# Transformer blocks with windowed attention, convolution mixing and feed-forward layers

A Trainium2 kernel in raw Bass, and a series of changes to it. Each change is traced through the code, then its result is given.

The kernel runs several attention, convolution and feed-forward stages over 512 tokens, with the weights and many of the activations split into a rounded `hi` part and a `lo` remainder for the TensorE products. `Plan` writes one list of jobs, and each engine's program walks that list and carries out its own share of every job. Weight units after the first three are fetched by SP into three slots: ScalarE writes `w_hi[s]`, and VectorE (`split_v`) or GpSimd (`split_g`) writes the remainder `w_lo[s]`. A `Signal` records the count at which each event will be complete, and the engines wait for these counts on semaphores. Dense results go to PSUM banks and are evacuated into `x`, a ring of five `z` buffers or `conv_c`, until a last norm scales the output.

## The inputs

The reference program's inputs, by name, type and shape:

~~~text
x: float32 [1, 512, 1024]
norm_mix: float32 [1, 1024]
w_in: float32 [1, 1024, 4352]
b_gate: float32 [1, 2048]
sink: float32 [1, 8]
rpb: float32 [1, 8, 15, 31]
w_proj_a: float32 [1, 512, 1024]
w_proj_b: float32 [1, 512, 1024]
w_out: float32 [1, 1024, 1024]
norm_mlp: float32 [1, 1024]
w_up: float32 [1, 1024, 4096]
w_down: float32 [1, 4096, 1024]
norm_final: float32 [1024]
ffn1_norm_2: float32 [2, 1024]
ffn1_wg_2: float32 [2, 1024, 2816]
ffn1_wu_2: float32 [2, 1024, 2816]
ffn1_wd_2: float32 [2, 2816, 1024]
mix_norm_2: float32 [2, 1024]
w_in_2: float32 [2, 1024, 2304]
conv_w_2: float32 [2, 3, 512]
attn_sink_2: float32 [2, 8]
w_out_2: float32 [2, 1024, 1024]
ffn2_norm_2: float32 [2, 1024]
ffn2_wg_2: float32 [2, 1024, 2816]
ffn2_wu_2: float32 [2, 1024, 2816]
ffn2_wd_2: float32 [2, 2816, 1024]
final_norm_2: float32 [1024]
~~~

## The kernel

This version passes the check below. Parts that the changes do not touch are left out, as marked.

~~~python
from contextlib import ExitStack
from dataclasses import dataclass
import numpy as np
from concourse import mybir
F32 = mybir.dt.float32
F32R = mybir.dt.float32r
ALU = mybir.AluOpType
ACT = mybir.ActivationFunctionType
AX_X = mybir.AxisListType.X
P = 128
TOKENS = 512
D_MODEL = 1024
HEAD = 64
HEADS = 8
KV_HEADS = 2
GROUP = HEADS // KV_HEADS
BLOCK = 128
BLOCKS = TOKENS // BLOCK
KT = D_MODEL // P
FF_CHUNK = 8
FF_RING = FF_CHUNK + 2
FF1_TILES = 4096 // P
FF2_TILES = 2816 // P
LAYERS_2 = 2
EPS = 1e-6
SCALE = HEAD ** -0.5
MASKED = 1e30
UNIT = KT * P
UNITS_HELD = 3
Z_RING = 5
WARMING = 11
GRID_W = 64
GRID_R = TOKENS // GRID_W
WIN_W = 16
BLOCK_C = BLOCK // GRID_R
SPAN_C = 2 * BLOCK_C
REL_C = 31
REL_PAD = (BLOCK_C - 1 + SPAN_C) * GRID_R
REL_ROWS = GRID_R * HEADS
FINAL = 8
HALF_BLOCK = BLOCK // 2
WINDOW_1 = [(max(0, i - 1) * BLOCK, (min(BLOCKS, i + 2) - max(0, i - 1)) * BLOCK) for i in range(BLOCKS)]
WINDOW_2 = [(max(0, i - 1) * BLOCK, (i + 1 - max(0, i - 1)) * BLOCK) for i in range(BLOCKS)]
WINDOW_B = [(0, BLOCK + HALF_BLOCK)] + [(i * BLOCK - HALF_BLOCK, 2 * BLOCK) for i in (1, 2)] + \
           [((BLOCKS - 1) * BLOCK - HALF_BLOCK, BLOCK + HALF_BLOCK)]
CHUNKS_V = [(j * BLOCK, BLOCK) for j in range(BLOCKS)]
CHUNKS_VB = [(0, HALF_BLOCK)] + [(j * BLOCK - HALF_BLOCK, BLOCK) for j in range(1, BLOCKS)] + \
            [(TOKENS - HALF_BLOCK, HALF_BLOCK)]
def whole_chunks(windows):
    return [[(s // BLOCK + c, c * BLOCK, BLOCK) for c in range(n // BLOCK)] for s, n in windows]
KEYS = {"a": WINDOW_1, "b": WINDOW_B, "c0": WINDOW_2, "c1": WINDOW_2}
CHUNKS = {"a": whole_chunks(WINDOW_1), "c0": whole_chunks(WINDOW_2), "c1": whole_chunks(WINDOW_2),
          "b": [[(i, 0, CHUNKS_VB[i][1]), (i + 1, CHUNKS_VB[i][1], CHUNKS_VB[i + 1][1])] for i in range(BLOCKS)]}
SINK = {"a": 0, "b": None, "c0": 1, "c1": 2}
EXP_SCALE = {"a": SCALE, "b": 1.0, "c0": SCALE, "c1": SCALE}
BUFFERS = {"a": 1, "b": 1, "c0": 2, "c1": 2}
MIX_NORM = {"a": 0, "c0": 3, "c1": 6}
GAIN = {0: 0, 1: 1, 3: 4, 4: 5, 5: 6, 6: 7, 7: 8}
class Signal:
    def __init__(self, handle, step=1):
        self.s, self.step, self.value, self.at = handle, step, 0, {}
    def will(self, key):
        assert key not in self.at, key
        self.value += self.step
        self.at[key] = self.value
    def __getitem__(self, key):
        return self.at[key]
class Once:
    def __init__(self, engine):
        self.e, self.had = engine, {}
    def wait_ge(self, semaphore, value):
        if value > self.had.get(semaphore.name, 0):
            self.had[semaphore.name] = value
            self.e.wait_ge(semaphore, value)
@dataclass
class Result:
    unit: int
    k_tiles: int
    columns: int
    source: tuple
    bank: int
    bank_before: int | None
    x_before: int | None = None
class Plan:
    SIGNALS = {
        "fetch": (), "split_first": ("first_hi", "first_lo"), "split_v": ("w_hi", "w_lo_v"), "split_g": ("w_hi", "w_lo_g"), "k_step": (), "k_last": (),
        "h_tile": ("h_hi", "h_lo"), "gain_product": ("gain_product",),
        "square_first": ("squared",), "square_zero": ("squared", "square_sum"), "square": ("squared", "square_sum"), "square_last": ("squared",),
        "scaled_first": ("scaled_squared",), "scaled": ("scaled_squared", "scaled_sum"),
        "norm": ("norm_summed", "rooted", "rms_inv"),
        "norm_twice": ("norm_summed", "scaled_summed", "mean_part", "mean_mixed", "rooted", "rms_inv"),
        "norm_first": ("first_rooted", "rms_first"), "rescale": ("rescaled",),
        "stack": ("stacked_hi",), "stack_lo": ("stacked_lo",), "v_evac": (), "v_turn": ("turned", "v_copied"),
        "project": ("project_hi",), "project_lo": ("project_lo",),
        "gate": ("gated",), "merge_a": (), "merge_b": ("merged", "mg_hi", "mg_lo"), "residual": (),
        "relu": ("positive_squared", "act_hi", "act_lo"), "silu": ("silued",), "product": ("product", "act_hi", "act_lo"),
        "conv_c": (), "conv_h": ("conv_u",), "conv_own": ("conv_own",), "conv_earlier": ("conv_back_1", "conv_back_2"),
        "conv_b": ("conv_out",), "conv_hi": ("project_hi",), "conv_lo": ("project_lo",), "pad_conv": ("conv_padded",),
        "score": ("scored", "biased"), "mask_bias": ("bias_half", "bias_masked"), "softmax": ("row_max", "sink_max", "neg_max", "sink_shift"),
        "exps": ("exped",), "turn": ("turned", "turn_copied"), "multiply": ("multiplied",),
        "normalise": ("row_total", "row_inv", "normalised"), "turn_out": ("turned", "y_hi"), "y_lo": ("y_lo",),
# ... lines 102 to 104 left out
    OF_SINKS = ("sink_max", "sink_shift", "row_total")
    def __init__(self, signals, units):
        self.sig, self.units, self.jobs = signals, units, []
        self.results, self.z_uses, self.banks = [], [], {}
        self.split_job, self.lo_by, self.unit_result = "split_v", {}, {}
        self.hidden, self.hidden_until = {}, []
        self.turns, self.values, self.scores, self.groups, self.chunks = [], [], [], {}, {}
        self.slot, self.beside = 0, []
        self.current, self.ready_results, self.pending_norm = 0, [], None
        self.h_last, self.x_result, self.phase_result = {}, {}, {}
    def add(self, job, key=(), r=None, z=None):
        self.jobs.append((job, key, r, z))
        for name in self.SIGNALS[job]:
            if name not in self.OF_SINKS or SINK[key[0]] is not None:
                self.sig[name].will(key)
        if r is not None and job not in ("k_step", "k_last"):
            self.sig["evacuated"].will(r)
    def value(self, name, key):
        return self.sig[name].s, self.sig[name].at[key]
    def later(self, slots, job, *key):
        self.beside.append((self.slot + slots, job, key))
        self.beside.sort(key=lambda step: step[0])
    def next_slot(self):
        while self.beside and self.beside[0][0] <= self.slot:
            self.run(*self.beside.pop(0)[1:])
        self.slot += 1
    def finish_beside(self):
        while self.beside:
            self.run(*self.beside.pop(0)[1:])
# ... lines 134 to 155 left out
            self.add("softmax", (name, i, g))
            self.later(2, "exps", name, i, g)
        elif job == "multiply" and key[2:] == (1, len(CHUNKS[key[0]][key[1]]) - 1):
            self.add("normalise", key[:2])
        elif job == "turn_out":
            self.later(1, "y_lo", *key)
        elif job == "conv_hi":
            self.later(2, "conv_lo", *key)
    def z(self, name, key):
        self.z_uses.append((name, key))
        return len(self.z_uses) - 1
    def z_free(self, j):
        name, key = self.z_uses[j - Z_RING]
        return self.value(name, key)
    def split(self, u):
        self.lo_by[u] = "w_lo_g" if self.split_job == "split_g" else "w_lo_v"
        self.add(self.split_job, u)
    def next_unit(self, r, slots=1):
        u = self.current
        self.unit_result[u] = r
        self.current += 1
        if u + UNITS_HELD < len(self.units):
            self.add("fetch", u + UNITS_HELD)
            self.later(slots, "split", u + UNITS_HELD)
    def result(self, unit, k_tiles, columns, source, bank=None):
        r = len(self.results)
        if bank is None:
            bank = (r if r < UNITS_HELD else r - 1) % 3
        self.results.append(Result(unit, k_tiles, columns, source, bank, self.banks.get(bank)))
        self.banks[bank] = r
        return r
    def steps(self, r, ks, slots=True):
        for k in ks:
            last = k == self.results[r].k_tiles - 1
            self.add("k_last" if last else "k_step", k, r)
            if last:
                self.sig["mm_done"].will(r)
            elif slots:
                self.next_slot()
    def dense(self, k_tiles, columns, source, closes_unit=True, bank=None):
        r = self.result(self.current, k_tiles, columns, source, bank)
        self.steps(r, range(k_tiles))
        if closes_unit:
            self.next_unit(r)
        self.next_slot()
        return r
# ... lines 202 to 249 left out
    def square(self, s, m):
        if m == 0:
            self.add("square_first", (s, m))
        else:
            self.add("square" if s > 0 else "square_zero", (s, m), None, self.z("square_sum", (s, m)))
    def norm_tile(self, s, m):
        self.add("h_tile", (s, m))
        self.square(s, m)
        if s == 2:
            if m == 0:
                self.add("scaled_first", (s, m))
            else:
                self.add("scaled", (s, m), None, self.z("scaled_sum", (s, m)))
    def output_norm_tile(self, m):
        if m < KT - 1:
            self.square(FINAL, m)
        else:
            self.add("square_last", (FINAL, m), None, self.z("norm_summed", FINAL))
        if m == KT - 2:
            self.add("warm_root")
    def stack(self, s, what):
        r = self.dense_h(s)
        self.add("stack", (s, what), r, self.z("stacked_lo", (s, what)))
        self.later(2, "stack_lo", s, what)
    def project_v(self, s, t, first):
        r = self.dense_h(s)
        starts = range(0, len(CHUNKS_V if t is None else CHUNKS_VB), 4)
        self.add("v_evac", (s, t), r, self.z("turned", (s, t, starts[-1])))
        for n, c in enumerate(starts):
            self.later(first + 2 * n, "v_turn", s, t, c)
    def project(self, s, what, t):
        r = self.dense_h(s)
        self.add("project", (what, t), r, self.z("project_lo", (what, t)))
        self.later(2, "project_lo", what, t)
    def qkv_gqa(self, s, after_v):
        self.stack(s, "k")
        self.project_v(s, None, after_v)
        for t in range(4):
            self.stack(s, t)
# ... lines 289 to 300 left out
    def out_projection(self, source, s):
        for m in range(KT):
            self.residual(m, self.dense(KT, 0, source))
            self.norm_tile(s, m)
    def residual(self, m, r):
        self.add("residual", m, r)
        self.results[r].x_before = self.x_result.get(m)
        self.x_result[m] = r
# ... lines 309 to 398 left out
    def hidden_free(self, key):
        s, t = key
        place = self.hidden[key]
        return self.phase_result[s] if t < FF_RING else self.hidden_until[place - FF_RING]
# ... lines 403 to 415 left out
def half(n):
    return slice(HEAD * n, HEAD * n + HEAD)
def block(i):
    return slice(i * BLOCK, (i + 1) * BLOCK)
def by_column(ap):
    return ap.rearrange("p (r c) -> p c r", r=GRID_R)
def column_major(ap):
    return ap.rearrange("p (c r) -> p c r", r=GRID_R)
def place(name, h):
    return h if name == "b" else 2 * (h % GROUP) + h // GROUP
def value_head(name, h):
    return h if name == "b" else h // GROUP
def two_blocks(nc, dram, out):
    stack = ExitStack()
    with stack:
        def sbuf(name, shape, dt=F32, on=stack):
            return on.enter_context(nc.sbuf_tensor(name, shape, dt))
        def signal(name, step=1):
            return Signal(stack.enter_context(nc.semaphore(name)), step)
# ... lines 435 to 502 left out
            conv_c = sbuf("conv_c", [P, TOKENS], F32, on)
            conv_y = sbuf("conv_y", [P, TOKENS], F32, on)
            conv_u = sbuf("conv_u", [P, TOKENS + 2], F32, on)
            dist_2 = sbuf("dist_2", [P, 2 * BLOCK], F32, on)
        bank = [stack.enter_context(nc.psum_tensor(f"bank{i}", [P, TOKENS], F32)) for i in range(8)]
        dense_bank, score_bank, turn_bank, value_bank = bank[0:4], bank[3:5], bank[5:7], bank[7]
        names = dict.fromkeys(name for of in Plan.SIGNALS.values() for name in of)
        signals = {name: signal(name) for name in [*names, "mm_done", "evacuated", "ones_set", "eps_set", "rel_cleared", "spread", "rms_spread", "output_done"]}
        landed = [signal(f"w_landed{i}", 16) for i in range(UNITS_HELD)]
        first_landed = [signal(f"first_landed{q}", 16) for q in range(KT)]
        x_landed = [signal(f"x_landed{m}", 16) for m in range(KT)]
        x_back = [signal(f"x_back{m}", 16) for m in range(KT)]
        in_landed = {name: signal(f"{name}_landed", 16) for name in
                     ("gains", "identity", "dist_1", "sinks", "gate_bias", "conv_w", "dist_2", "rel", "bias")}
        signals["rel_kept"] = signal("rel_kept", 16)
        out_stored = signal("out_stored", 16)
        units = plan_units(dram)
        plan = Plan(signals, units)
        jobs = plan.all()
        done = plan.value
        signals["rel_kept"].will(())
        queries = {"a": qa, "c0": q2, "c1": q2}
        keys_hi = {"a": ka_hi, "c0": k2_hi, "c1": k2_hi}
        keys_lo = {"a": ka_lo, "c0": k2_lo, "c1": k2_lo}
        values = {"a": va, "b": vb, "c0": v2, "c1": v2}
        probs_of = {1: probs_1, 2: probs_2}
        turned_of = {1: probs_t1, 2: probs_t2}
        out_q_of = {1: out_q1, 2: out_q2}
        y_hi_of = {"a": qa[:, 0:4, :], "b": qb_hi[:, :, :], "c0": q2[:, 0:4, :], "c1": q2[:, 0:4, :]}
        y_lo_of = {"a": qa[:, 4:8, :], "b": qb_lo[:, :, :], "c0": q2[:, 4:8, :], "c1": q2[:, 4:8, :]}
        name_of = {0: "a", 3: "c0", 6: "c1"}
# ... lines 534 to 548 left out
        def product_pairs(name, h):
            if name == "b":
                t, at = h // 2, half(h % 2)
                return [(qs[at, t, :], ks[at, t, :]) for qs, ks in ((qb_hi, kb_hi), (qb_hi, kb_lo), (qb_lo, kb_hi))]
            kv = h // GROUP
            return [(queries[name][:, h, :], keys_hi[name][:, kv, :]), (queries[name][:, h, :], keys_lo[name][:, kv, :])]
        def scores_need(name, h):
            return ("project_lo", ("qb", h // 2)) if name == "b" else ("stacked_lo", (MIX_NORM[name], h % GROUP))
        def values_need(name):
            return ("v_copied", (0, 3, 4)) if name == "b" else ("v_copied", (MIX_NORM[name], None, 0))
# ... lines 559 to 563 left out
        def turn_freed(n):
            job, key = plan.turns[n]
            if job == "norm_twice":
                return done("mean_mixed", key)
            return done({"v_turn": "v_copied", "turn": "turn_copied", "turn_out": "y_lo"}[job], key)
        def score_free(n):
            if n < 2:
                return done("evacuated", UNITS_HELD)
            return done("biased", plan.scores[n - 2])
        def stats(t, i, g):
            return t[:, i % 2, 4 * g:4 * g + 4]
        def by_place(t, name, i, g):
            first, step = place(name, 4 * g), place(name, 4 * g + 1) - place(name, 4 * g)
            return t[:, i % 2, first:first + 3 * step + 1:step]
        def x_is(s, m):
            if s == 0:
                return x_landed[m].s, 16
            return done("evacuated", x_of[s, m])
# ... lines 582 to 596 left out
        def project_parts(key):
            what, t = key
            if what == "qb":
                return qb_hi[:, t, :], qb_lo[:, t, :]
            if what == "kb":
                return kb_hi[:, t, :], kb_lo[:, t, :]
            return cv_hi[:, t, :], cv_lo[:, t, :]
        def first_part(q):
            return slice(P * q, P * q + P)
        def gate_buffer(n):
            return (gates_a if n < KT else gates_b)[:, n % 2, :]
        def h_gain(s, m):
            return gain_product[:, m:m + 1] if s == 2 else gains[:, GAIN[s], m:m + 1]
        def tensor_program(engine):
# ... lines 611 to 614 left out
            for job, key, r, zs in jobs:
# ... lines 616 to 691 left out
                elif job in ("norm", "norm_twice"):
# ... lines 693 to 697 left out
                    pe.wait_ge(*done("square_sum", (s, KT - 1)))
                    engine.matmul(value_bank[:, :], ones[:, :], square_sum[:, :], start=True, stop=True).then_inc(signals["norm_summed"].s, 1)
                    if job == "norm_twice":
                        at = turn_at[job, s]
# ... lines 702 to 704 left out
                elif job == "output":
                    pe.wait_ge(*done(*plan.values[-1]))
                    pe.wait_ge(*done("square_sum", (FINAL, KT - 2)))
                    for b in range(BLOCKS):
                        engine.matmul(value_bank[:, b:b + 1], square_sum[:, block(b)], ones[:, 0:1], start=b == 0, stop=False, skip_group_check=True)
                    pe.wait_ge(*done("squared", (FINAL, KT - 1)))
                    for b in range(BLOCKS):
                        summed = engine.matmul(value_bank[:, b:b + 1], z[zs[0] % Z_RING][:, block(b)], ones[:, 0:1], start=False, stop=True, skip_group_check=True)
# ... lines 713 to 719 left out
        for job, key, r, zs in jobs:
            if job == "v_evac":
                v_result[key], v_buffer[key] = r, zs
        def scalar_program(engine):
            act = Once(engine)
            act.wait_ge(signals["eps_set"].s, 1)
            engine.activation(root_ready[:, :], eps_col[:, :], ACT.Copy)
            def buffer(j):
                if j >= Z_RING:
                    act.wait_ge(*plan.z_free(j))
                return z[j % Z_RING][:, :]
            def square(key, to, m, event, scale=1.0):
                act.wait_ge(*x_is(*key))
                engine.activation(to, x[:, m, :], ACT.Square, scale=scale).then_inc(event.s, 1)
            for job, key, r, zs in jobs:
                if job == "split_first":
                    act.wait_ge(first_landed[key].s, 16)
                    engine.activation(all_hi[:, :, first_part(key)], all_raw[:, :, first_part(key)], ACT.Copy).then_inc(signals["first_hi"].s, 1)
                elif job in ("split_v", "split_g"):
                    u = key
                    s, width = u % UNITS_HELD, units[u][1]
                    act.wait_ge(landed[s].s, 16 * (u // UNITS_HELD))
                    act.wait_ge(*done("mm_done", plan.unit_result[u - UNITS_HELD]))
                    engine.activation(w_hi[s][:, 0:width], w_raw[s][:, 0:width], ACT.Copy).then_inc(signals["w_hi"].s, 1)
                elif job == "h_tile":
                    s, m = key
                    act.wait_ge(*x_is(s, m))
                    act.wait_ge(in_landed["gains"].s, 16)
                    if s > 0:
                        act.wait_ge(*done("mm_done", h_until[s]))
                    if s == 2:
                        act.wait_ge(*done("gain_product", ()))
                    engine.activation(h_hi[:, m, :], x[:, m, :], ACT.Copy, scale=h_gain(s, m)).then_inc(signals["h_hi"].s, 1)
                elif job == "square_first":
                    s, m = key
                    if s > 0:
                        act.wait_ge(*done("norm_summed", s - 1))
                    square(key, square_sum[:, :], m, signals["squared"])
                elif job in ("square", "square_zero", "square_last"):
                    square(key, buffer(zs), key[1], signals["squared"])
                elif job == "scaled_first":
                    square(key, scaled_sum[:, :], key[1], signals["scaled_squared"], gains[:, 2, key[1]:key[1] + 1])
                elif job == "scaled":
                    square(key, buffer(zs), key[1], signals["scaled_squared"], gains[:, 2, key[1]:key[1] + 1])
                elif job == "norm":
                    act.wait_ge(*done("norm_summed", key))
                    act.wait_ge(signals["eps_set"].s, 1)
                    engine.activation(buffer(zs), value_bank[:, :], ACT.Sqrt, bias=eps_col[:, :], scale=1 / D_MODEL).then_inc(signals["rooted"].s, 1)
                elif job == "norm_twice":
                    act.wait_ge(*done("mean_mixed", key))
                    engine.activation(buffer(zs[1]), z[zs[0] % Z_RING][:, :], ACT.Sqrt, bias=0.0, scale=1.0).then_inc(signals["rooted"].s, 1)
                elif job == "norm_first":
                    engine.activation(buffer(zs), value_bank[:, :], ACT.Sqrt, bias=eps_col[:, :], scale=1 / D_MODEL).then_inc(signals["first_rooted"].s, 1)
                elif job == "stack":
                    act.wait_ge(*done("evacuated", r))
# ... lines 775 to 794 left out
                elif job == "project":
                    act.wait_ge(*done("evacuated", r))
                    engine.activation(project_parts(key)[0], z[zs % Z_RING][:, :], ACT.Copy).then_inc(signals["project_hi"].s, 1)
                elif job == "conv_hi":
                    act.wait_ge(*done("conv_out", key))
                    engine.activation(cv_hi[:, key[1], :], z[conv_buffer[key] % Z_RING][:, :], ACT.Copy).then_inc(signals["project_hi"].s, 1)
                elif job == "conv_own":
                    layer, f = key
                    act.wait_ge(*done("conv_u", key))
                    act.wait_ge(in_landed["conv_w"].s, 16)
                    if f > 0:
                        act.wait_ge(*done("conv_out", (layer, f - 1)))
                    engine.activation(conv_y[:, :], conv_u[:, 2:TOKENS + 2], ACT.Copy, scale=conv_w[:, layer, f, 2:3]).then_inc(signals["conv_own"].s, 1)
                elif job == "gate":
                    n = key
                    act.wait_ge(*done("evacuated", r))
                    act.wait_ge(in_landed["gate_bias"].s, 16)
                    if n in (0, 1):
                        act.wait_ge(*done("turned", ("a", BLOCKS - 1)))
                        act.wait_ge(*done("y_lo", ("a", BLOCKS - 1)))
                    elif n in (KT, KT + 1):
                        act.wait_ge(*done("y_lo", ("b", BLOCKS - 1)))
                    else:
                        act.wait_ge(*done("evacuated", merge_result[n - 2]))
                    engine.activation(gate_buffer(n), z[zs % Z_RING][:, :], ACT.Sigmoid, bias=gate_bias[:, n:n + 1]).then_inc(signals["gated"].s, 1)
                elif job == "merge_b":
                    act.wait_ge(*done("merged", key))
                    engine.activation(mg_hi[:, key, :], z[zs % Z_RING][:, :], ACT.Copy).then_inc(signals["mg_hi"].s, 1)
                elif job == "relu":
                    place_ = plan.hidden[key] % FF_RING
# ... lines 825 to 828 left out
                    act.wait_ge(*done("positive_squared", key))
                    act.wait_ge(*done("mm_done", plan.hidden_free(key)))
                    engine.activation(act_hi[:, place_, :], squared, ACT.Copy).then_inc(signals["act_hi"].s, 1)
                elif job == "silu":
                    act.wait_ge(*done("evacuated", r))
                    act.wait_ge(*plan.z_free(zs[1]))
                    engine.activation(z[zs[1] % Z_RING][:, :], z[zs[0] % Z_RING][:, :], ACT.Silu).then_inc(signals["silued"].s, 1)
                elif job == "product":
                    act.wait_ge(*done("product", key))
                    act.wait_ge(*done("mm_done", plan.hidden_free(key)))
                    engine.activation(act_hi[:, plan.hidden[key] % FF_RING, :], z[zs[1] % Z_RING][:, :], ACT.Copy).then_inc(signals["act_hi"].s, 1)
                elif job == "exps":
                    name, i, g = key
# ... lines 842 to 851 left out
                        act.wait_ge(*done("sink_shift", key))
                        exps = engine.activation(by_place(sink_exp, name, i, g), stats(sink_shift, i, g), ACT.Exp)
                    exps.then_inc(signals["exped"].s, 1)
                elif job == "turn":
                    name, i, g, c = key
                    rows, at, n = CHUNKS[name][i][c][2], turn_at[job, key], chunk_at[key]
                    act.wait_ge(*done("turned", key))
                    if n >= 2:
                        act.wait_ge(*done("multiplied", plan.chunks[BUFFERS[name]][n - 2]))
                    engine.activation(turned_of[BUFFERS[name]][0:rows, n % 2, :], turn_bank[at % 2][0:rows, :], ACT.Copy).then_inc(signals["turn_copied"].s, 1)
                elif job == "turn_out":
                    name, i = key
                    act.wait_ge(*done("turned", key))
                    engine.activation(y_hi_of[name][:, :, block(i)], turn_bank[turn_at[job, key] % 2][:, :].rearrange("p (t n) -> p t n", t=4),
                                      ACT.Copy).then_inc(signals["y_hi"].s, 1)
                elif job == "warm_root":
                    act.wait_ge(signals["eps_set"].s, 1)
                    engine.activation(root_ready[:, :], eps_col[:, :], ACT.Sqrt)
                elif job == "output":
                    act.wait_ge(*done("norm_summed", FINAL))
                    engine.activation(token_root[:, :], value_bank[:, 0:BLOCKS], ACT.Sqrt, bias=eps_col[:, :], scale=1 / D_MODEL).then_inc(signals["rooted"].s, 1)
        h_until, conv_buffer, merge_result = {}, {}, {}
        for s in range(1, FINAL):
            h_until[s] = plan.h_last[s - 1]
        for job, key, r, zs in jobs:
            if job == "conv_b":
                conv_buffer[key] = zs
            elif job == "merge_a":
                merge_result[key] = r
            elif job == "merge_b":
                merge_result[KT + key] = r
        def stats_before(name, i):
            if i >= 2:
                return name, i - 2
            return {"a": None, "b": ("a", i + 2), "c0": ("b", i + 2), "c1": ("c0", i + 2)}[name]
        def vector_program(engine):
            v = Once(engine)
            engine.memset(ones[:, :], 1.0).then_inc(signals["ones_set"].s, 1)
            engine.memset(eps_col[:, :], EPS).then_inc(signals["eps_set"].s, 1)
            def scale_out(r, to, s, view=None):
                src, scale = dense_bank[plan.results[r].bank][:, :], rms_inv[:, :]
                if view is not None:
                    src, scale, to = view(src), view(scale), column_major(to)
                v.wait_ge(*done("rms_inv", s))
                v.wait_ge(*done("mm_done", r))
                engine.tensor_tensor(to, src, scale, ALU.mult).then_inc(signals["evacuated"].s, 1)
            def buffer(j):
                if j >= Z_RING:
                    v.wait_ge(*plan.z_free(j))
                return z[j % Z_RING][:, :]
            def rest(lo, value, hi, event):
                engine.tensor_tensor(lo, value, hi.bitcast(F32), ALU.subtract).then_inc(signals[event].s, 1)
            for job, key, r, zs in jobs:
                if job == "split_first":
                    v.wait_ge(*done("first_hi", key))
                    rest(all_lo[:, :, first_part(key)], all_raw[:, :, first_part(key)], all_hi[:, :, first_part(key)], "first_lo")
                elif job == "split_v":
                    s, width = key % UNITS_HELD, units[key][1]
                    v.wait_ge(*done("w_hi", key))
                    rest(w_lo[s][:, 0:width], w_raw[s][:, 0:width], w_hi[s][:, 0:width], "w_lo_v")
                elif job == "h_tile":
                    s, m = key
                    v.wait_ge(*done("h_hi", key))
                    engine.scalar_tensor_tensor(h_lo[:, m, :], x[:, m, :], h_gain(s, m), h_hi[:, m, :].bitcast(F32),
                                                ALU.mult, ALU.subtract).then_inc(signals["h_lo"].s, 1)
                elif job == "square_zero":
                    v.wait_ge(*done("squared", key))
# ... lines 919 to 921 left out
                elif job == "norm":
                    v.wait_ge(*done("rooted", key))
                    engine.reciprocal(rms_inv[:, :], z[zs % Z_RING][:, :]).then_inc(signals["rms_inv"].s, 1)
                elif job == "norm_twice":
                    mean, scaled_bank = buffer(zs[0]), turn_bank[turn_at[job, key] % 2]
                    v.wait_ge(*done("norm_summed", key))
                    engine.tensor_scalar(mean, value_bank[:, :], EPS / D_MODEL, EPS * EPS, ALU.mult, ALU.add).then_inc(signals["mean_part"].s, 1)
                    v.wait_ge(*done("scaled_summed", key))
                    v.wait_ge(*done("mean_part", key))
                    engine.scalar_tensor_tensor(mean, scaled_bank[:, :], 1 / D_MODEL, mean, ALU.mult, ALU.add).then_inc(signals["mean_mixed"].s, 1)
                    v.wait_ge(*done("rooted", key))
                    engine.reciprocal(rms_inv[:, :], z[zs[1] % Z_RING][:, :]).then_inc(signals["rms_inv"].s, 1)
                elif job == "norm_first":
# ... lines 935 to 941 left out
                elif job == "gain_product":
                    v.wait_ge(in_landed["gains"].s, 16)
                    engine.tensor_tensor(gain_product[:, :], gains[:, 2, :], gains[:, 3, :], ALU.mult).then_inc(signals["gain_product"].s, 1)
                elif job == "sinks_8":
# ... lines 946 to 1085 left out
                elif job == "output":
                    v.wait_ge(*done("rooted", FINAL))
                    engine.reciprocal(token_inv[:, :], token_root[:, :]).then_inc(signals["inverted"].s, 1)
                    spread = buffer(zs[1])
                    v.wait_ge(in_landed["identity"].s, 16)
                    v.wait_ge(*done("inverted", FINAL))
                    for b in range(BLOCKS):
                        engine.tensor_scalar(spread[:, block(b)], identity[:, :], token_inv[:, b:b + 1], None, ALU.mult).then_inc(signals["spread"].s, 1)
                    v.wait_ge(signals["rms_spread"].s, BLOCKS)
                    for m in range(KT):
                        v.wait_ge(*x_is(FINAL, m))
                        engine.scalar_tensor_tensor(x[:, m, :], x[:, m, :], gains[:, 9, m:m + 1], score_bank[0][:, :],
                                                    ALU.mult, ALU.mult).then_inc(signals["output_done"].s, 1)
# ... lines 1099 to 1102 left out
            elif job == "project":
                project_buffer[key] = zs
            elif job == "rescale":
                first_rescaled = max(q for q, result in enumerate(plan.results) if result.source[:2] == ("act", 1))
        def factor(r):
            return 0.5 if plan.results[r].source[0] == "act" and plan.results[r].source[1] > 1 else 1.0
        def out_before(name, i):
            if i > 0:
                return name, i - 1
            return {"a": None, "b": ("a", BLOCKS - 1), "c0": None, "c1": ("c0", BLOCKS - 1)}[name]
        def gpsimd_program(engine):
            pool = Once(engine)
            for job, key, r, zs in jobs:
                if job == "split_g":
                    s, width = key % UNITS_HELD, units[key][1]
                    pool.wait_ge(*done("w_hi", key))
                    engine.tensor_tensor(w_lo[s][:, 0:width], w_raw[s][:, 0:width], w_hi[s][:, 0:width].bitcast(F32),
                                         ALU.subtract).then_inc(signals["w_lo_g"].s, 1)
                elif job in ("square", "scaled"):
                    scaled = job == "scaled"
                    to = (scaled_sum if scaled else square_sum)[:, :]
                    name = "scaled_squared" if scaled else "squared"
                    pool.wait_ge(*done(name, key))
                    if key[1] > 1:
                        pool.wait_ge(*done("scaled_sum" if scaled else "square_sum", (key[0], key[1] - 1)))
                    engine.tensor_tensor(to, to, z[zs % Z_RING][:, :], ALU.add).then_inc(signals["scaled_sum" if scaled else "square_sum"].s, 1)
                elif job == "rel_bias":
                    rel_in, rel_out = (z[j % Z_RING] for j in zs)
                    for j in zs:
                        pool.wait_ge(*plan.z_free(j))
                    for i in range(GRID_R):
                        engine.dma_start(rel_in[i * HEADS:(i + 1) * HEADS, 0:GRID_R * REL_C].rearrange("h (a b) -> h a b", a=GRID_R),
                                         dram["rpb"][:, GRID_R - 1 - i:2 * GRID_R - 1 - i, :]).then_inc(in_landed["rel"].s, 16)
                    engine.memset(rel_out[0:REL_ROWS, 0:REL_PAD], 0.0).then_inc(signals["rel_cleared"].s, 1)
                    pad = GRID_R * GRID_R
                    pool.wait_ge(in_landed["rel"].s, 16 * GRID_R)
                    pool.wait_ge(signals["rel_cleared"].s, 1)
                    engine.tensor_copy(rel_out[0:REL_ROWS, pad:pad + REL_C * GRID_R].rearrange("p (d r) -> p d r", r=GRID_R),
                                       rel_in[0:REL_ROWS, 0:GRID_R * REL_C].rearrange("p (r d) -> p d r", r=GRID_R)).then_inc(signals["rel_spread"].s, 1)
                    pool.wait_ge(*done("rel_kept", ()))
                    for c in range(BLOCK_C):
                        off = (BLOCK_C - 1 - c) * GRID_R
                        engine.dma_start(rel_bias[c * GRID_R:(c + 1) * GRID_R, :, :],
                                         dram["rel_scratch"].rearrange("(r h) x -> r h x", h=HEADS)[:, :, off:off + 2 * BLOCK]).then_inc(in_landed["bias"].s, 16)
                elif job == "mask_bias":
                    i, g = key
                    first, lower, upper = {0: (HALF_BLOCK // GRID_R, (8, 24), (24, 32)), 1: (0, (0, 32), (0, 32)),
                                           3: (0, (0, 8), (8, 24))}[i]
                    heads = lambda t, a, b: t[:, 4 * g:4 * g + 4, :].rearrange("p h (j r) -> p h j r", r=GRID_R)[:, :, a:b, :]
                    pool.wait_ge(in_landed["bias"].s, 16 * BLOCK_C)
                    if i == 0:
                        pool.wait_ge(*done("multiplied", ("a", BLOCKS - 1, 1, len(CHUNKS["a"][BLOCKS - 1]) - 1)))
                    else:
                        pool.wait_ge(*done("biased", ("b", i - 1, g, GROUP - 1)))
                    for (a, b), sign, base, event in ((lower, 1, GRID_R - 1, "bias_half"), (upper, -1, (WIN_W - 1) * GRID_R, "bias_masked")):
                        in_place = i == 1 and sign < 0
                        if sign < 0:
                            pool.wait_ge(*done("bias_half", key))
                        engine.affine_select(out=heads(masked_bias, a - first, b - first),
                                             in_=heads(masked_bias, a, b) if in_place else heads(rel_bias, a, b),
                                             compare_op=ALU.is_ge, fill=-MASKED, base=base + sign * GRID_R * a,
                                             pattern=[[0, 4], [sign * GRID_R, b - a], [0, GRID_R]], channel_multiplier=-sign).then_inc(signals[event].s, 1)
                elif job == "merge_b":
                    m = key
                    pool.wait_ge(*done("merged", m))
                    engine.dma_start(x[:, m, :], dram["x"][m * P:(m + 1) * P, :]).then_inc(x_back[m].s, 16)
                elif job == "conv_h":
                    layer, f = key
                    pool.wait_ge(*done("evacuated", r))
                    if f > 0:
                        pool.wait_ge(*done("conv_back_2", (layer, f - 1)))
                    engine.tensor_tensor(conv_u[:, 2:TOKENS + 2], z[zs % Z_RING][:, :], conv_c[:, :], ALU.mult).then_inc(signals["conv_u"].s, 1)
                elif job == "conv_b":
                    pool.wait_ge(*done("evacuated", r))
                    pool.wait_ge(*done("conv_back_2", key))
                    engine.tensor_tensor(z[zs % Z_RING][:, :], z[zs % Z_RING][:, :], conv_y[:, :], ALU.mult).then_inc(signals["conv_out"].s, 1)
        def sync_program(engine):
            sp = Once(engine)
            def fetch(u):
                s, (src, width) = u % UNITS_HELD, units[u]
                if u < 2 * UNITS_HELD:
                    sp.wait_ge(*done("first_lo", KT - 1))
                else:
                    sp.wait_ge(*done(plan.lo_by[u - UNITS_HELD], u - UNITS_HELD))
                engine.dma_start(w_raw[s][:, 0:width], src).then_inc(landed[s].s, 16)
            engine.dma_start(gains[:, :, :], dram["gains"]).then_inc(in_landed["gains"].s, 16)
            for m in range(KT):
                engine.dma_start(x[:, m, :], dram["x"][m * P:(m + 1) * P, :]).then_inc(x_landed[m].s, 16)
                engine.dma_start(all_raw[:, :, first_part(m)], dram["w_in"][0:UNITS_HELD, :, m, :].rearrange("t p n -> p t n")).then_inc(first_landed[m].s, 16)
            engine.dma_start(identity[:, :], dram["identity"]).then_inc(in_landed["identity"].s, 16)
            engine.dma_start(dist_1[:, :], dram["dist_1"]).then_inc(in_landed["dist_1"].s, 16)
# ... lines 1194 to 1216 left out
def plan_units(dram):
    units = []
    def column_tiles(w, tiles):
        units.extend((w[t].rearrange("p k n -> p (k n)"), w.shape[2] * w.shape[3]) for t in tiles)
    def down(w, chunk, size):
        for m in range(KT):
            src = w[m, :, chunk * FF_CHUNK:chunk * FF_CHUNK + size, :].rearrange("p k n -> p (k n)")
            units.append((src, size * P))
    def mlp(ups, w_down, n_tiles):
        n_chunks = -(-n_tiles // FF_CHUNK)
        done = 0
        for c in range(n_chunks):
            size = min(FF_CHUNK, n_tiles - c * FF_CHUNK)
            until = min(n_tiles, c * FF_CHUNK + size + 1)
            for t in range(done, until):
                for w in ups:
                    column_tiles(w, [t])
            done = until
            down(w_down, c, size)
    column_tiles(dram["w_in"], range(18))
    for pair in range(KT // 2):
        column_tiles(dram["w_in"], [18 + 2 * pair, 19 + 2 * pair])
        column_tiles(dram["w_proj_a"], [pair])
    for pair in range(KT // 2):
        column_tiles(dram["w_in"], [26 + 2 * pair, 27 + 2 * pair])
        column_tiles(dram["w_proj_b"], [pair])
    column_tiles(dram["w_out"], range(KT))
    mlp([dram["w_up"]], dram["w_down"], FF1_TILES)
    for layer in range(LAYERS_2):
        mlp([dram["ffn1_wg"][layer], dram["ffn1_wu"][layer]], dram["ffn1_wd"][layer], FF2_TILES)
        column_tiles(dram["w_in_2"][layer], range(18))
        column_tiles(dram["w_out_2"][layer], range(KT))
        mlp([dram["ffn2_wg"][layer], dram["ffn2_wu"][layer]], dram["ffn2_wd"][layer], FF2_TILES)
    return units
def tiled(w, width=P, columns=None, rows=None):
    if rows is not None:
        w = w[rows]
    if columns is not None:
        w = w[:, columns]
    k, n = w.shape
    return np.ascontiguousarray(w.reshape(k // P, P, n // width, width).transpose(2, 1, 0, 3))
def head_order():
    return np.concatenate([np.arange(HEAD) + HEAD * h for m in range(GROUP) for h in (m, m + GROUP)])
def distances():
    query = np.arange(BLOCK)[:, None]
    both = np.abs(query + BLOCK - np.arange(3 * BLOCK)[None, :])
    past = query + BLOCK - np.arange(2 * BLOCK)[None, :]
    return (np.where(both <= BLOCK, both, MASKED).astype(np.float32),
            np.where((past >= 0) & (past < BLOCK), past, MASKED).astype(np.float32))
def kernel(**inputs):
# ... lines 1267 to 1313 left out
    dram = {name: nc.dram_tensor(f"{name}_dram", v.shape, mybir.dt.from_np(v.dtype), kind="ExternalInput").ap()
            for name, v in arrays.items()}
    dram["rel_scratch"] = nc.dram_tensor("rel_scratch_dram", (GRID_R * HEADS, REL_PAD), F32, kind="Internal").ap()
    out = nc.dram_tensor("out_dram", (D_MODEL, TOKENS), F32, kind="ExternalOutput").ap()
# ... lines 1318 to 1321 left out
~~~

## The check

Each version is built for the chip and then run in the instruction-level simulator with its race detector on. The run must end, and the outputs must be finite and agree with the reference within bounds. A version can fail by a data race (a PSUM bank conflict among them), a semaphore race, a deadlock, NaN or inf, wrong values, a read of memory that it has not written, or a refusal by the build. The simulator fills memory that was never written with NaN and refuses most reads of bytes that still belong to an earlier tile.

## Change 1, to the kernel above

~~~diff
--- before.py
+++ after.py
@@ -83,7 +83,7 @@
     x_before: int | None = None
 class Plan:
     SIGNALS = {
-        "fetch": (), "split_first": ("first_hi", "first_lo"), "split_v": ("w_hi", "w_lo_v"), "split_g": ("w_hi", "w_lo_g"), "k_step": (), "k_last": (),
+        "fetch": (), "split_first": ("first_hi", "first_lo"), "split_v": ("w_hi", "w_lo_v"), "split_g": ("w_hi", "w_minus"), "k_step": (), "k_last": (),
         "h_tile": ("h_hi", "h_lo"), "gain_product": ("gain_product",),
         "square_first": ("squared",), "square_zero": ("squared", "square_sum"), "square": ("squared", "square_sum"), "square_last": ("squared",),
         "scaled_first": ("scaled_squared",), "scaled": ("scaled_squared", "scaled_sum"),
@@ -168,8 +168,10 @@
         name, key = self.z_uses[j - Z_RING]
         return self.value(name, key)
     def split(self, u):
-        self.lo_by[u] = "w_lo_g" if self.split_job == "split_g" else "w_lo_v"
+        self.lo_by[u] = f"w_added{u % UNITS_HELD}" if self.split_job == "split_g" else "w_lo_v"
         self.add(self.split_job, u)
+        if self.split_job == "split_g":
+            self.sig[self.lo_by[u]].will(u)
     def next_unit(self, r, slots=1):
         u = self.current
         self.unit_result[u] = r
@@ -515,6 +517,8 @@
         in_landed = {name: signal(f"{name}_landed", 16) for name in
                      ("gains", "identity", "dist_1", "sinks", "gate_bias", "conv_w", "dist_2", "rel", "bias")}
         signals["rel_kept"] = signal("rel_kept", 16)
+        for i in range(UNITS_HELD):
+            signals[f"w_added{i}"] = signal(f"w_added{i}", 16)
         out_stored = signal("out_stored", 16)
         units = plan_units(dram)
         plan = Plan(signals, units)
@@ -741,6 +745,9 @@
                     act.wait_ge(landed[s].s, 16 * (u // UNITS_HELD))
                     act.wait_ge(*done("mm_done", plan.unit_result[u - UNITS_HELD]))
                     engine.activation(w_hi[s][:, 0:width], w_raw[s][:, 0:width], ACT.Copy).then_inc(signals["w_hi"].s, 1)
+                    if job == "split_g":
+                        act.wait_ge(*done("w_hi", u))
+                        engine.activation(w_lo[s][:, 0:width], w_hi[s][:, 0:width].bitcast(F32), ACT.Copy, scale=-1.0).then_inc(signals["w_minus"].s, 1)
                 elif job == "h_tile":
                     s, m = key
                     act.wait_ge(*x_is(s, m))
@@ -1115,9 +1122,8 @@
             for job, key, r, zs in jobs:
                 if job == "split_g":
                     s, width = key % UNITS_HELD, units[key][1]
-                    pool.wait_ge(*done("w_hi", key))
-                    engine.tensor_tensor(w_lo[s][:, 0:width], w_raw[s][:, 0:width], w_hi[s][:, 0:width].bitcast(F32),
-                                         ALU.subtract).then_inc(signals["w_lo_g"].s, 1)
+                    pool.wait_ge(*done("w_minus", key))
+                    engine.dma_start(w_lo[s][:, 0:width].bitcast(F32), w_raw[s][:, 0:width], accum_op=ALU.add).then_inc(signals[f"w_added{s}"].s, 16)
                 elif job in ("square", "scaled"):
                     scaled = job == "scaled"
                     to = (scaled_sum if scaled else square_sum)[:, :]
~~~

For `split_g` units, ScalarE now writes `-w_hi` into `w_lo`, and a GpSimd-issued accumulating DMA adds `w_raw`, counted by 16 on one semaphore per slot, `w_added{s}`. Two things are to be checked: whether `w_lo[s]` holds the full `-w_hi[s]` before the DMA starts adding, and whether each `w_added{s}` has at most one DMA in flight, so that its awaited count proves that unit landed.

For a `split_g` unit ScalarE first passes the waits on `landed[s]` and on `done("mm_done", plan.unit_result[u - UNITS_HELD])`, and only then writes `w_hi[s]` and `w_lo[s]`. Its second `activation` waits for `done("w_hi", u)`, so it reads a finished `w_hi[s]`, and it raises `w_minus` on its own completion. GpSimd awaits `done("w_minus", key)` before it issues the `dma_start`, whose destination is viewed as F32. The negated copy is therefore complete when the adding starts.

Each unit records 16 on `w_added{s}` through `will` and raises 16 through `then_inc`, so the n-th `split_g` unit of a slot stands at 16n. Split units start at 3, so `fetch(u + 3)` takes the `else` branch and awaits unit u's count. Any later DMA of that slot needs a later `landed[s]`, hence that fetch, hence unit u's full count. One DMA per semaphore is in flight. The Trainium skill, "DMA: Bandwidth & Descriptors", says the full 16 then means landed, so `w_raw[s]` is refilled only after it was read.

Verdict: it passes the check.

Result: the version passed the check.

## Change 2, to the kernel above

~~~diff
--- before.py
+++ after.py
@@ -83,7 +83,7 @@
     x_before: int | None = None
 class Plan:
     SIGNALS = {
-        "fetch": (), "split_first": ("first_hi", "first_lo"), "split_v": ("w_hi", "w_lo_v"), "split_g": ("w_hi", "w_lo_g"), "k_step": (), "k_last": (),
+        "fetch": (), "split_first": ("first_hi", "first_lo"), "split_v": ("w_hi", "w_lo_v"), "split_g": ("w_hi", "w_minus", "w_lo_g"), "k_step": (), "k_last": (),
         "h_tile": ("h_hi", "h_lo"), "gain_product": ("gain_product",),
         "square_first": ("squared",), "square_zero": ("squared", "square_sum"), "square": ("squared", "square_sum"), "square_last": ("squared",),
         "scaled_first": ("scaled_squared",), "scaled": ("scaled_squared", "scaled_sum"),
@@ -515,6 +515,7 @@
         in_landed = {name: signal(f"{name}_landed", 16) for name in
                      ("gains", "identity", "dist_1", "sinks", "gate_bias", "conv_w", "dist_2", "rel", "bias")}
         signals["rel_kept"] = signal("rel_kept", 16)
+        signals["w_lo_g"] = signal("w_lo_added", 16)
         out_stored = signal("out_stored", 16)
         units = plan_units(dram)
         plan = Plan(signals, units)
@@ -741,6 +742,9 @@
                     act.wait_ge(landed[s].s, 16 * (u // UNITS_HELD))
                     act.wait_ge(*done("mm_done", plan.unit_result[u - UNITS_HELD]))
                     engine.activation(w_hi[s][:, 0:width], w_raw[s][:, 0:width], ACT.Copy).then_inc(signals["w_hi"].s, 1)
+                    if job == "split_g":
+                        act.wait_ge(*done("w_hi", u))
+                        engine.activation(w_lo[s][:, 0:width], w_hi[s][:, 0:width].bitcast(F32), ACT.Copy, scale=-1.0).then_inc(signals["w_minus"].s, 1)
                 elif job == "h_tile":
                     s, m = key
                     act.wait_ge(*x_is(s, m))
@@ -1115,9 +1119,8 @@
             for job, key, r, zs in jobs:
                 if job == "split_g":
                     s, width = key % UNITS_HELD, units[key][1]
-                    pool.wait_ge(*done("w_hi", key))
-                    engine.tensor_tensor(w_lo[s][:, 0:width], w_raw[s][:, 0:width], w_hi[s][:, 0:width].bitcast(F32),
-                                         ALU.subtract).then_inc(signals["w_lo_g"].s, 1)
+                    pool.wait_ge(*done("w_minus", key))
+                    engine.dma_start(w_lo[s][:, 0:width].bitcast(F32), w_raw[s][:, 0:width], accum_op=ALU.add).then_inc(signals["w_lo_g"].s, 16)
                 elif job in ("square", "scaled"):
                     scaled = job == "scaled"
                     to = (scaled_sum if scaled else square_sum)[:, :]
~~~

For `split_g` units, ScalarE now writes `-w_hi` into `w_lo`, and a GpSimd-issued accumulating DMA adds `w_raw`, all units counting by 16 on the one semaphore `w_lo_added`. Two things are to be checked: whether ScalarE writes `w_lo[s]` only after the slot's previous matmuls have read it, and whether unit `u`'s `w_lo_g` count can be reached only once that unit's own DMA has landed.

ScalarE runs `act.wait_ge(*done("mm_done", plan.unit_result[u - UNITS_HELD]))` before its copy to `w_hi[s]`, and the new write of `w_lo[s]` stands after that copy, behind a further wait for `w_hi`. The result awaited is the one `next_unit` recorded for the slot's previous unit. The negated copy is held behind those matmuls, and this place is in order.

`signals["w_lo_g"]` is now one `Signal` with step 16, so the units record 16, 32, 48 and the DMAs raise as much. GpSimd waits only for `w_minus` before each `dma_start`. A second unit, in another slot, can thus be adding while the first unit's DMA is unfinished, and both count on `w_lo_added`. SP's `fetch` waits for 16 before it refills the first unit's `w_raw[s]`. The Trainium skill, "DMA: Bandwidth & Descriptors", warns that a later DMA's engine completions can fill an earlier one's count: ten increments of the first and six of the second also make 16. SP's wait can be met by either DMA, and the refill can overtake the read. That is a semaphore race.

Verdict: it fails with a semaphore race.

Result: the version failed with a semaphore race.

~~~text
SemaphoreRace: SP (I-19547) waits for semaphore $207 w_lo_added >= 16, which can be met by Pool (I-19124) (incremented it to 16) and also by Pool (I-19126) (incremented it to 32): on hardware the wait may pass after either.
~~~

## Change 3, on top of change 1

~~~diff
--- before.py
+++ after.py
@@ -745,9 +745,6 @@
                     act.wait_ge(landed[s].s, 16 * (u // UNITS_HELD))
                     act.wait_ge(*done("mm_done", plan.unit_result[u - UNITS_HELD]))
                     engine.activation(w_hi[s][:, 0:width], w_raw[s][:, 0:width], ACT.Copy).then_inc(signals["w_hi"].s, 1)
-                    if job == "split_g":
-                        act.wait_ge(*done("w_hi", u))
-                        engine.activation(w_lo[s][:, 0:width], w_hi[s][:, 0:width].bitcast(F32), ACT.Copy, scale=-1.0).then_inc(signals["w_minus"].s, 1)
                 elif job == "h_tile":
                     s, m = key
                     act.wait_ge(*x_is(s, m))
~~~

The change removes ScalarE's copy of `-w_hi` into `w_lo` for `split_g` units, together with its `w_minus` increment, and leaves GpSimd's accumulating DMA as it was. Two things are to be checked: whether `w_minus` still reaches the count GpSimd awaits before each `split_g` DMA, and whether `w_lo[s]` holds `-w_hi[s]` when that DMA adds `w_raw[s]`.

In the version it starts from, `SIGNALS` gives `split_g` the events `w_hi` and `w_minus`, so `will` records `w_minus` at 1 for the first such unit. The removed `activation` carried the `then_inc` on `w_minus`. ScalarE's remaining `split_g` code raises only `w_hi`, while GpSimd still runs `pool.wait_ge(*done("w_minus", key))`. The semaphore stays at 0 against a wait for 1, and GpSimd stops at its first `split_g` job.

`w_lo[s]` now has no write of `-w_hi[s]`, so the DMA would add `w_raw[s]` to whatever the slot held. That second fault is never reached, because the DMA stands behind the unmet wait.

Without the DMA, `w_added{s}` stays at 0. SP's `fetch(u + 3)` awaits 16 on it, so neither that fetch nor any after it is issued. ScalarE's split of unit u + 3 needs `landed[s]` from that fetch. GpSimd's later jobs are stuck in its queue too, and the engines that wait for them or for the missing units stop in turn. The kernel deadlocks.

Verdict: it deadlocks.

Result: the version deadlocked.

~~~text
DeadlockException: Deadlock detected!
simulate(): machine quiescent with 39 timeline(s) still parked — deadlock:
  core 0 I-12819: parked on SemWait { wait: SyncWait { sync_type: semaphore, id: 142, ant_name: Some("scored"), wait_mode: sem_ge_imm, wait_value: Some(5), wait_reg: None }, receive_overhead_ns: 7 }
  core 0 I-12821: parked on DeviceAcquire { device: Engine { engine: DVE, component: WAIT_STAGE }, role: OTHER, parts: DeviceParts { mask: 65535, mode: 0 } }
  core 0 I-12823: parked on DeviceAcquire { device: Engine { engine: DVE, component: WAIT_STAGE }, role: OTHER, parts: DeviceParts { mask: 65535, mode: 0 } }
  core 0 I-12825: parked on DeviceAcquire { device: Engine { engine: DVE, component: WAIT_STAGE }, role: OTHER, parts: DeviceParts { mask: 65535, mode: 0 } }
[cut]
~~~
